# A change to a kernel

A Trainium2 kernel in Tile. Each change is traced through the code before it is run; then its result is given, and at the end why.

## The inputs

From the reference program:

~~~python
D_MODEL = 1024
BATCH = 1
SEQ = 256
DEPTH = 2
N_EVEN = (DEPTH + 1) // 2
N_ODD = DEPTH // 2
EPS = 1e-6
GLA_HEADS = 4
GLA_DK = 64
GLA_DV = 128
GLA_RANK = 16
GLA_TAU = 16.0
GLA_CHUNK = 64
GLA_QK = GLA_HEADS * GLA_DK
GLA_V = GLA_HEADS * GLA_DV
SWA_HEADS = 8
SWA_KV_HEADS = 2
SWA_HEAD_DIM = 64
SWA_GROUP = SWA_HEADS // SWA_KV_HEADS
WINDOW = 128
SWA_BLOCK = 128
SWA_Q = SWA_HEADS * SWA_HEAD_DIM
SWA_KV = SWA_KV_HEADS * SWA_HEAD_DIM
N_BUCKETS = 32
MAX_DISTANCE = 128
IN_SPLITS = (GLA_QK, GLA_QK, GLA_V, GLA_V, GLA_RANK, SWA_Q, SWA_KV, SWA_KV)
IN_COLS = GLA_QK + GLA_QK + GLA_V + GLA_V + GLA_RANK + SWA_Q + SWA_KV + SWA_KV
MIX_OUT = GLA_V + SWA_Q
POOL_WINDOWS = (2, 4, 8, 16)
POOL_GROUP = D_MODEL // 4
D_FF = 4 * D_MODEL
DEPTH_2 = 1
PLE_DIM = 256
MOBA_HEADS = 8
MOBA_HEAD_DIM = D_MODEL // 16
MOBA_WIDTH = MOBA_HEADS * MOBA_HEAD_DIM
MOBA_BLOCK = 256
MOBA_TOPK = 3
MOBA_Q_CHUNK = 64
RET_HEADS = 4
RET_HEAD_DIM = D_MODEL // 8
RET_CHUNK = 256
def setup_inputs(seed=0):
    out = dict(first_inputs(seed))
    for name, value in second_inputs(seed + 1).items():
        if name != "x":
            out[name + "_2"] = value
    return out
def setup_inputs(seed=0):
    import zlib
    import numpy as np
    out = dict(_drawn_inputs(seed))
    spreads = {}
    factors = {'gla_b_gate': 6.075,
     'gla_norm_w': 5.666,
     'attn_sinks': 8.0,
     'attn_norm_2': 3.161,
     'ret_norm_2': 7.448,
     'ffn_norm_2': 11.904,
     'conv_b_2': 31.371,
     'ple_norm_2': 200.0,
     'final_norm_2': 23.822,
     'p_2': 8.0,
     'w_ple_2': 8.0,
     'w_ple_gate_2': 8.0}
    for name, (base, spread) in spreads.items():
        noise = np.random.default_rng([zlib.crc32(name.encode()), seed]).standard_normal(out[name].shape)
        drawn = base * np.exp(spread * noise) if base else spread * noise
        out[name] = __import__('jax').numpy.asarray(drawn.astype(out[name].dtype))
    for name, factor in factors.items():
        out[name] = (out[name] * factor).astype(out[name].dtype)
    return out
~~~

## The kernel

This version passes the check below. Parts that the changes do not touch are left out, as marked.

~~~python
from contextlib import ExitStack
import numpy as np
import concourse.bass as bass
import concourse.tile as tile
from concourse import mybir
from concourse.masks import make_identity
from concourse._compat import with_exitstack
F32 = mybir.dt.float32
F32R = mybir.dt.float32r
BF16 = mybir.dt.bfloat16
I32 = mybir.dt.int32
AF = mybir.ActivationFunctionType
ALU = mybir.AluOpType
AX = mybir.AxisListType
P = 128
S = 256
D = 1024
KC = 8
# ... lines 19 to 28 left out
def bform(w, nper=2 * P):
    k, n = w.shape
    u = n // nper
    return w.reshape(k // P, P, u, nper).transpose(2, 1, 0, 3).reshape(u, P, (k // P) * nper)
# ... lines 33 to 52 left out
def constants():
# ... lines 54 to 66 left out
    sm = np.ones((P, 2 * S), np.float32)
# ... lines 68 to 77 left out
    dec = np.where(t >= 0, np.exp(log_g[None, :, None] * np.maximum(t, 0)), 0.0) * P ** -0.5
    out["decay"] = dec.reshape(P, 4 * 2 * P).astype(np.float32)
# ... lines 80 to 86 left out
def pack(inputs):
# ... lines 88 to 113 left out
    gq, gk, gv, gg, glr, sq, sk, sv = (
        w[:, :256], w[:, 256:512], w[:, 512:1024], w[:, 1024:1536], w[:, 1536:1552], w[:, 1552:2064], w[:, 2064:2192], w[:, 2192:2320],
    )
    sqh = sq.reshape(D, 2, 4, 64).transpose(0, 2, 1, 3).reshape(D, 512)
    out["wa"] = kform(np.concatenate([gv, gg], axis=1), 2)
    out["wb"] = kform(np.concatenate([gq, gk, sk, sv, sqh[:, :128], glr, np.zeros((D, 112), np.float32)], axis=1), 2)
    out["wsq1"] = bform(sqh[:, 128:256], P)[0]
    out["wsq2"] = bform(sqh[:, 256:512])[0]
# ... lines 122 to 125 left out
    out["w1"] = np.stack([bform(a["mlp_w1"][l]) for l in range(2)])
    out["w2"] = np.stack([kform(a["mlp_w2"][l], 2) for l in range(2)])
# ... lines 128 to 130 left out
    out["w_qk"] = np.concatenate([bform(mq), bform(mk), bform(rq), bform(rk)], axis=0)
# ... lines 132 to 134 left out
    out["w_ug"] = bform(ug.reshape(D, 22 * 256))
# ... lines 136 to 143 left out
class Job:
    def __init__(self, load, parts):
        self.load, self.parts = load, list(parts)
# ... lines 147 to 158 left out
class Net:
    E = 4
    R = 4
    def __init__(self, ctx, tc, a, out):
# ... lines 163 to 168 left out
        self.hp = pool("acts", 2)
# ... lines 170 to 173 left out
        self.bgq = []
# ... lines 175 to 178 left out
    def by_hand(self):
        return self.tc.manual_schedule(engines={mybir.EngineType.DVE, mybir.EngineType.Activation})
    def table(self, name="natural_log_exp_and_others"):
        self.tc.keep_in_program_order(self.nc.scalar.preload_act_table_set(name))
# ... lines 183 to 185 left out
    def g(self, shape, name="g", dtype=F32):
        n = int(np.prod(shape[1:]))
        assert n <= (2048 if dtype == BF16 else 1024)
        t = self.gp.tile([shape[0], n], dtype, tag="g", name=self.name(name))
        if len(shape) == 2:
            return t
        if len(shape) == 3:
            return t.rearrange("p (a b) -> p a b", a=shape[1])
        return t.rearrange("p (a b c) -> p a b c", a=shape[1], b=shape[2])
    def sm(self, n, name="s"):
        return self.tp.tile([P, 16], F32, tag="sm", name=self.name(name))[:, :n]
    def bank(self, name="bk"):
        return self.wkp.tile([P, 512], F32, tag="wk", name=self.name(name))
    def accs(self):
        return [self.accp.tile([P, D], F32, tag="acc", name=self.name("acc")) for _ in range(2)]
    def dma(self, out, in_):
        self.nc.sync.dma_start(out, in_)
    def col(self, name, i=None):
        at, n = COL[name]
        return self.colpack[:, at : at + n] if i is None else self.colpack[:, at + i : at + i + 1]
# ... lines 206 to 209 left out
    def bg(self, n=1, ahead=1):
        for _ in range(n):
            if not self.bgq:
                return
            for j in self.bgq[:ahead]:
                j.fetch()
            self.bgq[0].parts.pop(0)()
            if not self.bgq[0].parts:
                self.bgq.pop(0)
    def prefetch(self, ahead):
        for j in self.bgq[:ahead]:
            j.fetch()
    def take(self, job, ahead=1):
        while job in self.bgq:
            self.bg(1, ahead)
        return job.w
# ... lines 226 to 233 left out
    def split(self, hi, lo, src):
        self.nc.scalar.copy(hi, src)
# ... lines 236 to 241 left out
    def unit_halves(self, raws, k):
        tile = lambda s: self.wp.tile([P, HALF], F32R, tag="half", name=self.name(s))
        parts = [(raw, tile("hi"), tile("lo")) for raw in raws]
        upper = lambda r, h, l: lambda: self.nc.scalar.copy(h, r)
# ... lines 246 to 253 left out
    def mm3(self, out, l, r, start, stop):
        mm = self.nc.tensor.matmul
        mm(out, l[0], r[0], start=start, stop=False, skip_group_check=True)
        mm(out, l[1], r[0], start=False, stop=False, skip_group_check=True)
        mm(out, l[0], r[1], start=False, stop=stop, skip_group_check=True)
    def aform(self, out, xT, w, tb, ks, first, last, c0=0):
        n = out.shape[-1]
        ts = slice(tb * P, tb * P + P)
        for i, (kx, kw) in enumerate(ks):
            for c in range(0, n, 512):
                e = min(n, c + 512)
                self.mm3(
                    out[:, c:e],
                    (xT[0][:, kx, ts], xT[1][:, kx, ts]),
# ... lines 268 to 271 left out
    def bform(self, out, xT, w, c, ks, first, last):
        for i, (kx, kw) in enumerate(ks):
            self.mm3(
                out,
                w.chunk(kw, c, c + P),
                (xT[0][:, kx, :], xT[1][:, kx, :]),
                first and i == 0,
                last and i == len(ks) - 1,
            )
    def acts(self, name="hT"):
        return (
            self.hp.tile([P, KC, S], F32R, tag="hh", name=self.name(name)),
            self.hp.tile([P, KC, S], F32R, tag="hl", name=self.name(name)),
        )
    def rsig(self, out, ms, scale, eps):
        t = self.sm(int(np.prod(out.shape[1:])), "ln")
        if len(out.shape) == 3:
            t = t.rearrange("p (a b) -> p a b", a=out.shape[1])
        self.nc.scalar.activation(t, ms, AF.Ln, bias=eps, scale=scale)
        self.nc.scalar.activation(out, t, AF.Exp, scale=-0.5)
    def squares(self, src, vector=False):
        junk = self.g([P, D], "junk")
        t = self.sm(1, "st")
        if vector:
            self.nc.vector.scalar_tensor_tensor(junk, src, 1.0, src, ALU.mult, ALU.mult, accum_out=t)
# ... lines 297 to 299 left out
    def root(self, t):
        r = self.sm(1, "r")
# ... lines 302 to 305 left out
    def diag(self, r):
        t = self.dgp.tile([P, P], F32, tag="dg", name=self.name("dg"))
        self.nc.vector.tensor_scalar_mul(t, self.ident, r)
        return t
    def chain(self, tb, xT, A, B=None, x=None, r=None, how="d"):
# ... lines 311 to 316 left out
        else:
            xn = self.g([P, D], "xn")
            for h in range(2):
# ... lines 320 to 322 left out
                else:
                    nc.scalar.activation(xn[:, hs], x[:, hs], AF.Copy, scale=r)
        def turn(together=False, shared=False):
            splits = []
            for h in range(2):
                b = self.bank("tr").rearrange("p (a b) -> p a b", a=4)
                for i in range(4):
# ... lines 330 to 333 left out
                    else:
                        nc.tensor.transpose(b[:, i], xn[:, at], self.ident)
                v = self.g([P, 4, P], "v")
                if B is None:
                    nc.vector.tensor_mul(v, b, A[:, 4 * h : 4 * h + 4, None].to_broadcast([P, 4, P]))
                else:
                    for i in range(4):
                        kc = 4 * h + i
                        a_, b_ = A[:, kc : kc + 1], B[:, kc : kc + 1]
                        if h and shared:
                            nc.vector.tensor_scalar(v[:, i], b[:, i], a_, b_, op0=ALU.mult, op1=ALU.add)
                        else:
                            nc.scalar.activation(v[:, i], b[:, i], AF.Identity, scale=a_, bias=b_)
                dst = (slice(None), slice(4 * h, 4 * h + 4), slice(tb * P, tb * P + P))
                splits.append(lambda dst=dst, v=v: self.split(xT[0][dst], xT[1][dst], v))
# ... lines 349 to 353 left out
    def update(self, tb, acc, G=None):
# ... lines 355 to 364 left out
    def gated(self, tb, acc, G):
# ... lines 366 to 369 left out
        def add(h):
            x = self.x[tb][:, h * 512 : h * 512 + 512]
            nc.vector.tensor_add(x, x, ts[h])
        return mul, add
    def ada(self, l, j, gscale=None):
# ... lines 375 to 379 left out
        def ss(kc, t, w):
            nc.vector.scalar_tensor_tensor(w, w, 1.0, self.crow, ALU.mult, ALU.mult, accum_out=o.raw[:, t, kc : kc + 1])
        def ab(k0, k1):
            s = slice(k0, k1)
            t = self.sm(k1 - k0, "t")
            nc.vector.tensor_add(t, o.raw[:, 1, s], self.col(f"bsc{l}{j}")[:, s])
            nc.vector.scalar_tensor_tensor(o.A[:, s], t, 1.0, self.col(f"nw{l}{j}")[:, s], ALU.add, ALU.mult)
            nc.vector.tensor_add(o.B[:, s], o.raw[:, 0, s], self.col(f"bsh{l}{j}")[:, s])
# ... lines 388 to 396 left out
        def row_job(key, i, src, bias):
            def load():
                if i == 0:
                    o.acc[key] = self.ap.tile([P, D], F32, tag="acc", name=self.name("racc"))
                    nc.gpsimd.memset(o.acc[key], 0.0)
                    nc.gpsimd.dma_start(o.acc[key][0:1, :], bias)
                job.w = self.fetch(src[i])
            def part(t):
                w = job.w[t]
                kc = 2 * i + t
                nc.vector.scalar_tensor_tensor(o.acc[key], w, self.ccol[:, kc : kc + 1], o.acc[key], ALU.mult, ALU.add)
            job = Job(load, [lambda: part(0), lambda: part(1)])
            return job
        def fin(key, done):
            parts = [self.g([P, D], "gs", F32R) for _ in range(2)]
            self.split(*parts, o.acc[key])
            for h in range(2):
                hs = slice(h * 512, h * 512 + 512)
                b = self.bank("gb")
# ... lines 416 to 418 left out
        def gate_done(hs, b):
# ... lines 420 to 423 left out
            if gscale is None:
                nc.scalar.copy(o.G[:, hs], b)
            else:
                nc.vector.tensor_mul(o.G[:, hs], b, o.gs[:, hs])
        def shift_done(hs, b):
            if hs.start == 0:
                o.Brow = self.g([P, D], "Brow")
            nc.scalar.copy(o.Brow[:, hs], b)
        def scale_done(hs, b):
            if hs.start == 0:
                o.Arow = self.row(self.r_nw10, D, "Arow")
            nc.vector.scalar_tensor_tensor(o.Arow[:, hs], b, 1.0, o.Arow[:, hs], ALU.add, ALU.mult)
        o.acc = {}
        o.ss, o.ab = ss, ab
        rows = lambda key, src, bias: [row_job(key, i, src, bias) for i in range(4)]
# ... lines 439 to 442 left out
        o.g_fin = lambda: fin("g", gate_done)
# ... lines 444 to 446 left out
    def finals(self, accs, xT, units, mid, end, first=True):
        ws = [u() for u, _ in units]
        while self.bgq:
            self.bg()
        for tb in range(2):
            for i, (w, (_, ks)) in enumerate(zip(ws, units)):
                xt = xT(i) if callable(xT) else xT
                self.aform(accs[tb], xt, w, tb, ks, first and i == 0, i == len(units) - 1)
            (end if tb else mid)()
    def tok_split(self, src, xT, kc0, tb, scale=None):
        b = self.bank("mt")
        for i in range(4):
            self.nc.tensor.transpose(b[:, i * P : i * P + P], src[:, i * P : i * P + P], self.ident)
        dst = (slice(None), slice(kc0, kc0 + 4), slice(tb * P, tb * P + P))
        b = b.rearrange("p (a b) -> p a b", a=4)
        if scale is None:
            self.split(xT[0][dst], xT[1][dst], b)
        else:
            hi, lo = xT[0][dst], xT[1][dst]
            self.nc.scalar.activation(hi, b, AF.Identity, scale=scale)
            self.nc.vector.scalar_tensor_tensor(lo, b, scale, hi.bitcast(F32), ALU.mult, ALU.subtract)
    def setup(self):
        nc, a = self.nc, self.a
        cp = self.cp
        self.ident = cp.tile([P, P], F32, name="ident")
        make_identity(nc, self.ident)
# ... lines 473 to 475 left out
        nc.scalar.copy(self.ones_r, ones)
# ... lines 477 to 485 left out
        for tb in range(2):
            t = cp.tile([P, D], F32, name=f"x{tb}")
            self.dma(t, a["x"][tb * P : tb * P + P])
            self.x.append(t)
        nc.scalar.activation(self.crow, self.crow, AF.Silu)
        self.ccol = cp.tile([P, KC], F32, name="ccol")
        nc.scalar.activation(self.ccol, self.col("c"), AF.Silu)
        self.table()
# ... lines 494 to 498 left out
    def scores(self, tb, q, k, bias, nsink, order, fill=0):
# ... lines 500 to 503 left out
        nm = self.sm(8, "nm")
        den = self.sm(8, "den")
        for p0 in range(0, 8, per):
            hh = order[p0 : p0 + per]
            hs = slice(hh[0], hh[-1] + 1, hh[1] - hh[0])
            b = self.bank("sc").rearrange("p (a b) -> p a b", a=per)
            bias(b, hh, nk, lambda h: (q(h, tb), k(h, nk)))
            m = self.sm(per, "m")
# ... lines 512 to 514 left out
            else:
                nc.vector.scalar_tensor_tensor(nm[:, hs], m, -1.0, nsink[:, hs], ALU.mult, ALU.min)
            self.bg(fill, 3)
            for i, h in enumerate(hh):
                nc.scalar.activation(
                    s[(p0 + i) // 4][:, (p0 + i) % 4, :nk], b[:, i], AF.Exp, bias=nm[:, h : h + 1], accum_out=den[:, h : h + 1]
                )
        if nsink is not None:
            es = self.sm(8, "es")
            nc.vector.tensor_sub(es, nm, nsink)
            nc.scalar.activation(es, es, AF.Exp)
            nc.vector.tensor_add(den, den, es)
        rd = self.sm(8, "rd")
        nc.vector.reciprocal(rd, den)
        return s, rd
    def values(self, tb, state, v, order):
        nc = self.nc
        s, rd = state
        pTs = []
        for hg in range(2):
            pT = self.g([P, tb + 1, 4, P], "pT")
            pTs.append(pT)
            for kb in range(tb + 1):
                b = self.bank("pt").rearrange("p (a b) -> p a b", a=4)
                for i in range(4):
                    nc.tensor.transpose(b[:, i], s[hg][:, i, kb * P : kb * P + P], self.ident)
                nc.scalar.copy(pT[:, kb], b)
        def products():
            o = self.bank("o").rearrange("p (h d) -> p h d", h=8)
            for p in range(8):
                h = order[p]
# ... lines 546 to 548 left out
            nc.vector.tensor_mul(ow.rearrange("p (h d) -> p h d", h=8), o, rd[:, :, None].to_broadcast([P, 8, 64]))
            return ow
        return products
    def hybrid_start(self, ad):
# ... lines 553 to 567 left out
        jobs += self.bgq
        self.bgq = jobs
# ... lines 570 to 575 left out
        xT = self.acts("h0")
# ... lines 577 to 579 left out
        for tb in range(2):
            nc.vector.tensor_scalar_mul(xn[tb], self.x[tb], rs[tb])
        def turn(h):
            for tb in range(2):
                b = self.bank("tr")
                for i in range(4):
                    kc = 4 * h + i
                    nc.tensor.transpose(b[:, i * P : i * P + P], xn[tb][:, kc * P : kc * P + P], self.ident)
                nc.scalar.copy(xnT[h][:, :, tb * P : tb * P + P], b.rearrange("p (a b) -> p a b", a=4))
        def mod(kc):
            job = self.bgq.pop(0)
            assert job is mods[kc]
            for t in range(2):
                ad.ss(kc, t, job.w[t])
            self.prefetch(4)
            ad.ab(kc, kc + 1)
            v = self.g([P, S], "v")
            nc.scalar.activation(
                v, xnT[kc // 4][:, kc % 4], AF.Identity, scale=ad.A[:, kc : kc + 1], bias=ad.B[:, kc : kc + 1]
            )
            nc.scalar.copy(xT[0][:, kc], v)
            return lambda: nc.vector.tensor_sub(xT[1][:, kc], v, xT[0][:, kc].bitcast(F32))
        def weights(job, low):
            assert self.bgq.pop(0) is job
# ... lines 604 to 607 left out
            self.prefetch(4)
            return job.w
        def upper(job):
            job.upper[0]()
            job.upper[1]()
        turn(0)
        accs = self.accs()
        low = mod(0)
        upper(was[0])
        wa = weights(was[0], low)
        turn(1)
        b = self.bank("rb")
        nc.tensor.matmul(b[:8, :384], rb, oh, start=True, stop=True)
        rbd = self.g([8, 384], "rbd")
        nc.scalar.copy(rbd, b[:8, :384])
        scr = self.dp.tile([8, 384], F32, name="scr")
        banks = [self.bank("fm").rearrange("p (a b) -> p a b", a=2) for _ in range(4)]
        for i in range(4):
            if i:
                low = mod(2 * i)
                upper(was[i])
                low2 = mod(2 * i + 1)
                upper(wbs[i])
                low()
                wa = weights(was[i], low2)
            for tb in range(2):
                self.aform(accs[tb], xT, wa, tb, [(2 * i, 0)], i == 0, False)
            low = None
            if i == 0:
                low = mod(1)
                upper(wbs[0])
            wb = weights(wbs[i], low)
            for tb in range(2):
                self.aform(accs[tb], xT, wa, tb, [(2 * i + 1, 1)], False, i == 3)
            if i == 1:
                self.dma(scr, rbd)
                o.sink = self.row(self.r_sink, 8, "sink")
            if i == 2:
                o.wg = self.g([16, S], "wg")
                self.dma(o.wg, a["gla_wg"])
                o.smask = self.g([P, 512], "smask")
                self.dma(o.smask, a["smask"])
                o.cmask = self.cp.tile([P, P], I32, name="cmask")
                self.dma(o.cmask, a["cmask"])
                o.flip = self.cp.tile([P, P], F32, name="flip")
                self.dma(o.flip, a["flip"])
                o.bias = [self.g([P, 4, S], "bias") for _ in range(2)]
# ... lines 655 to 660 stand in the diff
                    o.glr = self.cp.tile([16, S], F32, name="glr")
                    nc.scalar.copy(o.glr, banks[3][:16, 1])
                    o.sq = self.g([P, 4, S], "sq")
                    nc.scalar.activation(o.sq[:, 0], banks[3][:, 0], AF.Copy, scale=0.125)
                if i == 3 and f == 4:
                    for t in range(2):
                        nc.tensor.matmul(banks[3][:, t], o.wg[:, t * P : t * P + P], o.glr, start=True, stop=True)
        nc.vector.tensor_scalar_mul(o.sink, o.sink, -1.0)
        o.xT, o.accs, o.banks = xT, accs, banks
        return o
    def hybrid(self, ad, nxt, mid, end):
        nc, a = self.nc, self.a
        jsq = [self.unit_job(a["wsq1"], KC, 1024), self.unit_job(a["wsq2"], KC)]
        jwo = [self.unit_job(a["w_out"][u], 2) for u in range(4)]
        g, m = ad.g_jobs(), nxt.s_jobs()
        self.bgq = jsq + g[:2] + jwo[:2] + g[2:] + jwo[2:] + m
        with self.tc.manual_schedule(engines={mybir.EngineType.DVE, mybir.EngineType.Activation, mybir.EngineType.SP}):
            o = self.hybrid_start(ad)
        xT, accs0, banks = o.xT, o.accs, o.banks
# ... lines 680 to 749 stand in the diff
                lambda h, tb: sq[half(h), h % 4, tb * P : tb * P + P],
                lambda h, nk: skT[half(h), 0, :nk],
                window,
                sink,
                order,
                fill,
# ... lines 756 to 774 stand in the diff
                hp = slice(hf * 64, hf * 64 + 64)
                b = self.bank("at")[:, :S].rearrange("p (h i) -> p h i", h=2)
# ... lines 777 to 785 stand in the diff
                hp, blk = (h % 2) * 64, h // 2
                nc.tensor.matmul(
                    b[hp : hp + 64, blk], ke[ps, c // 2, blk, hp : hp + 64], gv[ps, c // 2, h * P : h * P + P], start=True, stop=True
                )
            t = self.g([P, 2, P], "st")
            if c == 0:
                nc.vector.tensor_copy(t, b)
# ... lines 793 to 803 stand in the diff
            ss = self.sm(4, "ss").rearrange("p (a b) -> p a b", a=2)
            cs_ = [c for c in (2 * tb, 2 * tb + 1) if c > 0]
            os_ = []
            for hf in range(2):
                hp = slice(hf * 64, hf * 64 + 64)
                o = self.bank("og")[:, :S].rearrange("p (h e) -> p h e", h=2)
                os_.append(o)
                for blk in range(2):
                    h = 2 * blk + hf
                    nc.tensor.matmul(o[:, blk], aT[:, hf, blk], gv[:, tb, h * P : h * P + P], start=True, stop=False, skip_group_check=True)
# ... lines 814 to 820 stand in the diff
            self.bg(fill, 3)
            r = self.sm(4, "r").rearrange("p (a b) -> p a b", a=2)
            self.rsig(r, ss, 1.0 / P, self.eps)
            g4 = gw[:, tb].rearrange("p (a b e) -> p a b e", a=2, b=2)
            for hf in range(2):
                for blk in range(2):
                    nc.vector.scalar_tensor_tensor(
# ... lines 828 to 863 stand in the diff
        end(accs)
    def pooling(self, ad):
        nc, a = self.nc, self.a
        o = Ada()
        pT = self.acts("pl")
        band = [self.g([P, 2, 4, P], "band"), self.g([P, 1, 4, P], "band")]
        src = a["band"].rearrange("p (b g t) -> p b g t", b=3, g=4)
        self.dma(band[0], src[:, :2])
        self.dma(band[1], src[:, 2:])
        ht = []
        def load():
            upper, lower, o.w = self.unit_halves(self.fetch(a["pool_w"]), 8)
            o.acc = self.accs()
            for f in upper:
                f()
            def rest():
                for f in lower:
                    f()
            return rest
        halves = [slice(i * 512, i * 512 + 512) for i in range(2)]
        def scaled(tb):
            h = self.g([P, D], "ht")
            ht.append(h)
            for hs in halves:
                nc.vector.tensor_mul(h[:, hs], self.x[tb][:, hs], ad.Arow[:, hs])
        def norm(tb, r):
            for hs in halves:
                nc.vector.scalar_tensor_tensor(ht[tb][:, hs], ht[tb][:, hs], r, ad.Brow[:, hs], ALU.mult, ALU.add)
        def pool(tb):
            ts = slice(tb * P, tb * P + P)
            bs = [self.bank("pl").rearrange("p (a b) -> p a b", a=4) for _ in range(2)]
            for src in range(tb + 1):
                for kc in range(8):
                    f, g = slice(kc * P, kc * P + P), kc // 2
                    m = band[0][:, tb, g] if src == tb else band[1][:, 0, g]
                    nc.tensor.matmul(
                        bs[kc // 4][:, kc % 4], ht[src][:, f], m, start=src == 0 and kc % 4 == 0, stop=src == tb, skip_group_check=True
                    )
            def split(i):
                ks = slice(4 * i, 4 * i + 4)
                self.split(pT[0][:, ks, ts], pT[1][:, ks, ts], bs[i])
            return split
        def mix(tb):
            for g in range(4):
                self.aform(o.acc[tb][:, g * S : g * S + S], pT, o.w, tb, [(k, k) for k in (2 * g, 2 * g + 1)], True, True)
        o.load, o.scaled, o.norm, o.pool, o.mix = load, scaled, norm, pool, mix
        return o
    def entry(self, srcs, xT):
        nc = self.nc
        allk = [(k, k) for k in range(KC)]
# ... lines 914 to 931 left out
        def run(tb, post=None, between=None):
            n = len(srcs)
            t = self.g([P, n, S], "tok")
            tok.append(t)
            for u, w in enumerate(o.ws):
                if between and tb == 0 and u == n - 1:
                    between()
                b = self.bank("en")
                self.aform(b[:, :S], xT, w, tb, allk, True, True)
                nc.scalar.copy(t[:, u], b[:, :S])
# ... lines 942 to 947 left out
        def fin(u, post):
            b = self.bank("et")
            for f in range(2):
                for tb in range(2):
                    c = f * S + tb * P
                    nc.tensor.transpose(b[:, c : c + P], tok[tb][:, u, f * P : f * P + P], self.ident)
# ... lines 954 to 956 left out
    def mlp(self, l, xT, en, mid, end):
        nc, a = self.nc, self.a
        allk = [(k, k) for k in range(KC)]
        E, R = self.E, self.R
# ... lines 961 to 968 left out
        def up(u):
            w = self.unit(a["w1"][l, u], KC)
            b = self.bank("up")
            for f in range(2):
                self.bform(b[:, f * S : f * S + S], xT, w, f * P, allk, True, True)
            return b
        first = []
        en.run(1, post, lambda: first.append(up(E)))
        accs = None
        down = lambda d: self.unit(a["w2"][l, d], 2)
        ks = [(0, 0), (1, 1)]
        for u in range(E, 16):
# ... lines 981 to 987 left out
            self.bg(3 + d % 2 if l == 0 else 4)
# ... lines 989 to 991 left out
    def mixer2_entry(self, xT):
# ... lines 993 to 998 left out
        def run(tb, between=None):
            for u in range(4):
                if between and u == 3:
                    between()
                self.aform(o.accs[tb], xT, o.ws[u], tb, [(2 * u, 0), (2 * u + 1, 1)], u == 0, u == 3)
            nc.scalar.copy(o.mv[:, tb], o.accs[tb][:, :512])
# ... lines 1005 to 1007 left out
    def mixer2(self, xT, en, mid, end):
        nc, a = self.nc, self.a
        allk = [(k, k) for k in range(KC)]
# ... lines 1011 to 1016 left out
        nc.scalar.copy(dist, t)
        t = self.g([P, 8, P], "slopes")
        self.dma(t, a["slopes"].rearrange("p (h q) -> p h q", h=8))
        nc.scalar.copy(slopes, t)
        def project(dst, i, j, scale=1.0):
            w = self.unit(a["w_qk"][2 * i + j], KC)
            b = self.bank("qk").rearrange("p (a b) -> p a b", a=2)
            for f in range(2):
                self.bform(b[:, f], xT, w, f * P, allk, True, True)
            nc.scalar.activation(dst[:, 2 * j : 2 * j + 2], b, AF.Copy, scale=scale)
# ... lines 1027 to 1031 left out
        mT = self.acts("m2")
        half = lambda h: slice((h % 2) * 64, (h % 2) * 64 + 64)
        def alibi(b, hh, nk, qk):
            for i, h in enumerate(hh):
                nc.tensor.matmul(b[:, i], *qk(h), start=True, stop=False, skip_group_check=True)
                nc.tensor.matmul(b[:, i], slopes[:, h], dist[:, S - nk :], start=False, stop=True, skip_group_check=True)
        order = [0, 2, 4, 6, 1, 3, 5, 7]
        def m_scores(tb):
            return self.scores(
# ... lines 1041 to 1045 left out
                order,
            )
        def m_values(tb, st):
            ow = self.values(tb, st, lambda h, kb: mv[:, kb, h * 64 : h * 64 + 64], order)()
            self.tok_split(ow, mT, 0, tb)
        rq, rk = self.g([P, 4, S], "rq"), self.g([P, 4, S], "rk")
        dec = self.g([P, 4, S], "dec")
        self.dma(dec, a["decay"].rearrange("p (h t) -> p h t", h=4))
        s0 = m_scores(0)
        project(rq, 2, 0)
        m_values(0, s0)
        s1 = m_scores(1)
        project(rq, 2, 1)
        project(rk, 3, 0)
        m_values(1, s1)
# ... lines 1061 to 1063 left out
        for hg in range(2):
            b = self.bank("rs").rearrange("p (a b) -> p a b", a=2)
# ... lines 1066 to 1068 left out
            nc.vector.tensor_mul(p0[:, 2 * hg : 2 * hg + 2], b, dec[:, 2 * hg : 2 * hg + 2])
        p1 = self.g([P, 4, P], "p1")
        b = self.bank("rs").rearrange("p (a b) -> p a b", a=4)
        for h in range(4):
            nc.tensor.matmul(b[:, h], rk[:, h, P:], rq[:, h, P:], start=True, stop=True)
        nc.vector.tensor_mul(p1, b, dec[:, :, :P])
        ws = [self.unit(a["w_rg"][u], 4) for u in range(2)]
        gw = self.g([P, 2, 512], "rgw")
        def gate(tb):
            b = self.bank("rg")
            for u in range(2):
                self.aform(b, xT, ws[u], tb, [(4 * u + k, k) for k in range(4)], u == 0, u == 1)
            nc.scalar.activation(gw[:, tb], b, AF.Silu)
            nc.vector.tensor_mul(gw[:, tb], gw[:, tb], rn)
        def retention(tb):
            o = self.bank("ro").rearrange("p (h e) -> p h e", h=4)
# ... lines 1085 to 1090 left out
            for h in range(4):
                st = self.sm(6, "bn")
                nc.vector.bn_stats(st, o[:, h])
                nc.vector.bn_aggr(mvr[:, h], st)
            r = self.sm(4, "r")
            self.rsig(r, mvr[:, :, 1], 1.0, self.gn_eps)
            orr = self.g([P, 512], "orr")
            for h in range(4):
                nc.vector.tensor_scalar(
                    orr[:, h * P : h * P + P], o[:, h], mvr[:, h, 0:1], r[:, h : h + 1], op0=ALU.subtract, op1=ALU.mult
                )
            nc.vector.tensor_mul(orr, orr, gw[:, tb])
# ... lines 1103 to 1105 left out
        self.table()
        rets = [retention(0), retention(1)]
        accs = self.accs()
        for tb in range(2):
            self.tok_split(rets[tb], mT, 4, tb)
        units = [(lambda u=u: self.unit(a["w_out_2"][u], 2), [(2 * u, 0), (2 * u + 1, 1)]) for u in range(4)]
        self.finals(accs, mT, units, lambda: mid(accs), lambda: end(accs))
    def ffn(self, xT, en, mid, end):
        nc, a = self.nc, self.a
        allk = [(k, k) for k in range(KC)]
        sT = [None] * 11
        def post(j, b):
            up, gt = b[:, :S], b[:, S:]
            u = self.g([P, S], "u")
            nc.scalar.activation(u, up, AF.Identity, bias=self.col("cb", j), scale=self.col("cw2", j))
            nc.vector.scalar_tensor_tensor(u[:, 1:], up[:, : S - 1], self.col("cw1", j), u[:, 1:], ALU.mult, ALU.add)
            nc.vector.scalar_tensor_tensor(u[:, 2:], up[:, : S - 2], self.col("cw0", j), u[:, 2:], ALU.mult, ALU.add)
# ... lines 1123 to 1129 left out
        def up(j):
            w = self.unit(a["w_ug"][j], KC)
            b = self.bank("up")
            for f in range(2):
                self.bform(b[:, f * S : f * S + S], xT, w, f * P, allk, True, True)
            return b
        E, R = 4, 4
        first = []
        self.table("gelu_apprx_tanh_and_others")
        en.run(1, post, lambda: first.append(up(E)))
        accs = None
# ... lines 1141 to 1152 left out
        self.table()
# ... lines 1154 to 1156 left out
    def per_layer(self):
# ... lines 1158 to 1165 left out
        def half(tb):
            for h in range(2):
                hs = slice(h * 512, h * 512 + 512)
                b = self.bank("ple")
                self.aform(b, pT, w, tb, [(0, 0), (1, 1)], True, True, hs.start)
                nc.scalar.copy(out[tb][:, hs], b)
        return out, half
    def run(self):
        nc, a = self.nc, self.a
        self.setup()
        ad = {(l, j): self.ada(l, j, self.r_pool if (l, j) == (1, 0) else None) for l in range(2) for j in range(2)}
        E = self.E
        def link(chain, en, fill=0):
            turn = chain(1)
            en.load()
            def between():
                turn()
                self.bg(fill, 2)
            en.run(0, between=between)
        h1 = self.acts("h1")
        e1 = self.entry([a["w1"][0, u] for u in range(E)], h1)
        def c1(tb, accs):
            self.update(tb, accs[tb], ad[0, 0].G)
            return self.chain(tb, h1, ad[0, 1].A, ad[0, 1].B, how="m")
        d = ad[1, 0]
        def end1(accs):
            fin = lambda f: Job(None, [f])
            self.bgq = (
                ad[0, 1].g_jobs()
                + d.p_jobs()
                + [fin(ad[0, 1].g_fin)]
# ... lines 1197 to 1200 left out
                + ad[1, 1].s_jobs()
                + [fin(d.g_fin)]
            )
            link(lambda tb: c1(tb, accs), e1, 6)
        self.hybrid(ad[0, 0], ad[0, 1], lambda accs: c1(0, accs)(), end1)
        box = {}
        def mid(accs):
            pl = box["pl"] = self.pooling(d)
            with self.by_hand():
                self.update(0, accs[0], ad[0, 1].G)
                sq = self.squares(self.x[0])
                pl.scaled(0)
                r = self.root(sq)
# ... lines 1214 to 1216 left out
        def end(accs):
            pl = box["pl"]
            h3 = box["h3"] = self.acts("h3")
            e3 = box["e3"] = self.entry([a["w1"][1, u] for u in range(E)], h3)
            e3.fetch()
            G, A, B = d.G, ad[1, 1].A, ad[1, 1].B
            with self.by_hand():
                e3.upper(0)
                mul, add = self.gated(1, accs[1], ad[0, 1].G)
# ... lines 1226 to 1231 left out
                add(0)
                add(1)
                sq = self.squares(self.x[1])
                pl.scaled(1)
                r = self.root(sq)
                e3.upper(1)
                mul, add = self.gated(0, pl.acc[0], G)
# ... lines 1239 to 1241 left out
                add(0)
                split = pl.pool(1)
                split(0)
                add(1)
                split(1)
                pl.mix(1)
                sq = self.squares(self.x[0])
                e3.lower(0, 0)
                turn = self.chain(0, h3, A, B, self.x[0], self.root(sq), "d")
                e3.lower(0, 1)
                e3.upper(2)
                e3.lower(1, 0)
                turn(True, True)
                e3.lower(1, 1)
                mul, add = self.gated(1, pl.acc[1], G)
                mul(0)
                mul(1)
                e3.lower(2)
                e3.upper(3)
                add(0)
                add(1)
                sq = self.squares(self.x[1])
                e3.lower(3)
                turn = self.chain(1, h3, A, B, self.x[1], self.root(sq), "d")
            e3.run(0, between=turn)
        self.mlp(0, h1, e1, mid, end)
        self.bgq = ad[1, 1].g_jobs() + [Job(None, [lambda: None, ad[1, 1].g_fin])]
        def c4(tb, accs):
            self.update(tb, accs[tb], ad[1, 1].G)
# ... lines 1271 to 1277 left out
            rr = self.sm(1, "rr")
            nc.vector.scalar_tensor_tensor(rr, q, r, r, ALU.mult, ALU.mult)
            r2 = self.sm(1, "r2")
            self.rsig(r2, rr, 1.0 / D, self.eps)
            nc.vector.tensor_mul(r2, r2, r)
            turn = self.chain(tb, box["h4"], self.col("attn"), None, y, r2, how="s")
            nc.vector.tensor_scalar_mul(x, y, r)
            return turn
        def mid4(accs):
            box["h4"] = self.acts("h4")
# ... lines 1288 to 1290 left out
        self.mlp(1, box["h3"], box["e3"], mid4, lambda accs: link(lambda tb: c4(tb, accs), box["e4"]))
        def c5(tb, accs):
            self.update(tb, accs[tb])
            return self.chain(tb, box["h5"], self.col("ffn"), how="m")
        def mid5(accs):
            box["h5"] = self.acts("h5")
# ... lines 1297 to 1304 left out
        def c6(tb, accs):
            self.update(tb, accs[tb])
            return self.chain(tb, box["h6"], self.col("ple"), how="s")
        def mid6(accs):
            box["h6"] = self.acts("h6")
            box["fin2"] = self.row(self.r_fin2, D, "fin2")
            c6(0, accs)()
        def end6(accs):
            ws = [self.unit(a["w_pg"][u], 2) for u in range(4)]
            class Gate:
                def __init__(g, tb, at, n):
                    g.tb, g.n, g.hs = tb, n, slice(at, at + n)
                    g.b = self.bank("pg")[:, :n]
# ... lines 1318 to 1322 left out
                def add(g):
# ... lines 1324 to 1331 left out
            def out(tb, o, ss):
                t, r = self.sm(1, "t"), self.sm(1, "r")
                nc.vector.tensor_reduce(t, ss, axis=AX.X, op=ALU.add)
                self.rsig(r, t, 1.0 / D, self.eps)
                for h in range(2):
# ... lines 1337 to 1339 left out
                    else:
                        nc.scalar.activation(o[:, hs], o[:, hs], AF.Copy, scale=r)
# ... lines 1342 to 1344 left out
            with self.by_hand():
                os_ = [self.g([P, D], "o") for _ in range(2)]
                ss = [self.sm(2, "ss"), self.sm(3, "ss")]
                self.table("sigmoid_and_others")
                g0[0].sigmoid()
                g0[0].add()
# ... lines 1351 to 1354 left out
                g0[1].add()
                g0[1].sums(ss[0][:, 1:2])
                g0[1].scaled(os_[0])
                self.table()
                out(0, os_[0], ss[0])
                self.table("sigmoid_and_others")
# ... lines 1361 to 1363 left out
                g1[0].add()
# ... lines 1365 to 1367 left out
                g1[1].add()
                g1[2].sigmoid()
                self.table()
                sums(1)
                g1[2].add()
# ... lines 1373 to 1393 left out
~~~

## The check

Each version is built for the chip and then run in the instruction-level simulator with its race detector on. The run must end, and the outputs must be finite and agree with the reference within bounds. A version can fail by a data race, a semaphore race, a deadlock, NaN or inf, wrong values, a read of memory that it has not written, or a refusal by the build. The simulator fills memory that was never written with NaN and refuses most reads of bytes that still belong to an earlier tile. Tile gives a tile its slot at its first write; tiles of one tag take their slots in the order in which the code first writes them, while other ready work may be reordered; a deadlock over slots is found when the kernel is built.

## Change 1, to the kernel above

~~~diff
--- before.py
+++ after.py
@@ -655,6 +655,12 @@
                 for t in range(2):
                     by_query = bass.AP(tensor=scr.tensor, offset=scr.offset + 4 * t * 384, ap=[[1, P], [384, 4], [1, S]])
                     self.dma(o.bias[t], by_query)
+            if i == 3:
+                o.gw = self.g([P, 2, 512], "gw")
+                self.table("silu_and_others")
+                for tb in range(2):
+                    nc.scalar.activation(o.gw[:, tb], accs[tb][:, 512:], AF.Silu)
+                self.table()
             for f in (7, 6, 5, 4, 3, 2, 1, 0):
                 self.bform(banks[f // 2][:, f % 2], xT, wb, f * P, [(2 * i, 0), (2 * i + 1, 1)], i == 0 and f % 2 == 1, i == 3)
                 if i == 3 and f == 6:
@@ -680,70 +686,31 @@
         wg, smask, cmask, sink, flip, bias = o.wg, o.smask, o.cmask, o.sink, o.flip, o.bias
         allk = [(k, k) for k in range(KC)]
         sq, lg = o.sq, banks[3]
-        w1 = self.take(jsq[0], 3)
+        gw = o.gw
+        gv = self.g([P, 2, 512], "gv")
         skT = self.g([P, 2, S], "skv")
-        nc.scalar.copy(skT, banks[2])
         az = self.g([P, 2, S], "az")
         la = self.g([P, 2, S], "la")
-        gv = self.g([P, 2, 512], "gv")
-        gw = self.g([P, 2, 512], "gw")
-        for tb in range(2):
-            nc.vector.tensor_copy(gv[:, tb], accs0[tb][:, :512])
-        w2 = self.take(jsq[1], 3)
-        for b in range(2):
-            nc.scalar.activation(az[:, b], lg[:, b], AF.Abs, bias=self.col("bg", b))
-            nc.vector.tensor_scalar(la[:, b], lg[:, b], self.col("bg", b), 0.0, op0=ALU.add, op1=ALU.min)
-        nc.scalar.activation(az, az, AF.Exp, scale=-1.0)
-        nc.scalar.activation(az, az, AF.Ln, bias=1.0)
-        self.bg(2, 3)
-        nc.vector.tensor_sub(la, la, az)
+        cs = self.g([P, 2 * S], "cs")
+        k_sb = self.g([P, 2, S], "gk")
+        q_sb = self.g([P, 2, S], "gq")
+        e1, e2, e3f = (self.g([P, 2 * S], f"e{i}") for i in (1, 2, 3))
         flat = lambda t: t.rearrange("p a b -> p (a b)")
-        cs = self.g([P, 2 * S], "cs")
-        nc.vector.tensor_tensor_scan(cs, smask, flat(la), 0.0, ALU.mult, ALU.add)
-        k_sb = self.g([P, 2, S], "gk")
-        nc.scalar.copy(k_sb, banks[1])
-        q_sb = self.g([P, 2, S], "gq")
-        nc.scalar.activation(q_sb, banks[0], AF.Copy, scale=0.125)
-        b = self.bank("sq")
-        self.bform(b[:, :S], xT, w1, 0, allk, True, True)
-        b2 = self.bank("sq").rearrange("p (a b) -> p a b", a=2)
-        for f in range(2):
-            self.bform(b2[:, f], xT, w2, f * P, allk, True, True)
-        cs8 = cs.rearrange("p (c t) -> p c t", c=8)
-        e3 = self.g([P, 8, 64], "e3")
-        nc.vector.tensor_sub(e3, cs8[:, :, 63:64].to_broadcast([P, 8, 64]), cs8)
-        e1 = self.g([P, 2 * S], "e1")
-        e2 = self.g([P, 2 * S], "e2")
-        nc.scalar.activation(e2, cs, AF.Exp, scale=-1.0 / 16)
-        nc.scalar.activation(e1, cs, AF.Exp, scale=1.0 / 16)
-        nc.scalar.activation(e3, e3, AF.Exp, scale=1.0 / 16)
-        dec = self.sm(8, "dec")
-        nc.scalar.activation(dec, cs8[:, :, 63], AF.Exp, scale=1.0 / 16)
-        nc.scalar.activation(sq[:, 1], b[:, :S], AF.Copy, scale=0.125)
-        self.bg(1, 3)
-        nc.vector.tensor_mul(e2, e2, flat(k_sb))
-        nc.vector.tensor_mul(e1, e1, flat(q_sb))
-        e3f = e3.rearrange("p c t -> p (c t)")
-        nc.vector.tensor_mul(e3f, e3f, flat(k_sb))
-        self.table("silu_and_others")
-        for tb in range(2):
-            nc.scalar.activation(gw[:, tb], accs0[tb][:, 512:], AF.Silu)
-        self.table()
-        nc.scalar.activation(sq[:, 2:4], b2, AF.Copy, scale=0.125)
-        self.bg(2, 3)
-        qt = e1.rearrange("p (a b) -> p a b", a=2)
-        kt = e2.rearrange("p (a b) -> p a b", a=2)
+        chunks = lambda t: t.rearrange("p (c t) -> p c t", c=8)
+        sv = self.g([P, 2, P], "sv")
+        ke = self.g([P, 2, 2, P], "ke")
+        mT = self.acts()
         aTs = []
         for tb in range(2):
             aTs.append(self.g([P, 2, 2, P], "aT"))
             nc.gpsimd.memset(aTs[tb].rearrange("p a b c -> p (a b c)"), 0.0)
         half = lambda h: slice((h // 4) * 64, (h // 4) * 64 + 64)
+        order = list(range(8))
         def window(b, hh, nk, qk):
             for i, h in enumerate(hh):
                 nc.tensor.matmul(b[:, i], *qk(h), start=i == 0, stop=False, skip_group_check=True)
             r = bias[hh[0] // 4][:, hh[0] % 4 : hh[-1] % 4 + 1, S - nk : S]
             nc.tensor.matmul(b, flip, r, start=False, stop=True, skip_group_check=True)
-        order = list(range(8))
         def win_scores(tb, fill):
             return self.scores(
                 tb,
@@ -756,19 +723,7 @@
             )
         def win_values(tb, st):
             return self.values(tb, st, lambda h, kb: sv[:, kb, half(h)], order)
-        sv = self.g([P, 2, P], "sv")
-        b = self.bank("sv")
-        for tb in range(2):
-            nc.tensor.transpose(b[:, tb * P : tb * P + P], skT[:, 1, tb * P : tb * P + P], self.ident)
-        nc.scalar.copy(sv, b[:, :S].rearrange("p (a b) -> p a b", a=2))
-        mT = self.acts("m0")
-        ke = self.g([P, 2, 2, P], "ke")
-        b = self.bank("ke").rearrange("p (t a f) -> p t a f", t=2, a=2)
-        for tb in range(2):
-            for blk in range(2):
-                nc.tensor.transpose(b[:, tb, blk], e3f[:, blk * S + tb * P : blk * S + tb * P + P], self.ident)
-        nc.scalar.copy(ke, b)
-        s0 = win_scores(0, 1)
+        qt, kt = (t.rearrange("p (a b) -> p a b", a=2) for t in (e1, e2))
         def within(tb):
             ts = slice(tb * P, tb * P + P)
             for hf in range(2):
@@ -777,9 +732,8 @@
                 for blk in range(2):
                     nc.tensor.matmul(b[:, blk], kt[hp, blk, ts], qt[hp, blk, ts], start=True, stop=True)
                 nc.vector.copy_predicated(aTs[tb][:, hf], cmask[:, None, :].to_broadcast([P, 2, P]), b)
-        within(0)
-        st = [None]
-        for c in range(3):
+        states = [None]
+        def state(c):
             b = self.bank("ds")[:, :S].rearrange("p (a e) -> p a e", a=2)
             ps = slice((c % 2) * 64, (c % 2) * 64 + 64)
             for h in range(4):
@@ -793,11 +747,9 @@
             else:
                 for blk in range(2):
                     nc.vector.scalar_tensor_tensor(
-                        t[:, blk], st[c][:, blk], dec[:, blk * 4 + c : blk * 4 + c + 1], b[:, blk], ALU.mult, ALU.add
+                        t[:, blk], states[c][:, blk], dec[:, blk * 4 + c : blk * 4 + c + 1], b[:, blk], ALU.mult, ALU.add
                     )
-            st.append(t)
-            self.bg(1, 3)
-        within(1)
+            states.append(t)
         def outputs(tb, fill):
             aT = aTs[tb]
             og = self.g([P, 2, 2, P], "og")
@@ -814,7 +766,7 @@
                     for c in cs_:
                         cp_ = slice((c % 2) * 64, (c % 2) * 64 + 64)
                         nc.tensor.matmul(
-                            o[cp_, blk], qt[hp, blk, c * 64 : c * 64 + 64], st[c][hp, blk], start=False, stop=c == cs_[-1], skip_group_check=True
+                            o[cp_, blk], qt[hp, blk, c * 64 : c * 64 + 64], states[c][hp, blk], start=False, stop=c == cs_[-1], skip_group_check=True
                         )
                 for blk in range(2):
                     nc.scalar.activation(og[:, blk, hf], o[:, blk], AF.Square, accum_out=ss[:, blk, hf : hf + 1])
@@ -828,36 +780,85 @@
                         og[:, blk, hf], os_[hf][:, blk], r[:, blk, hf : hf + 1], g4[:, blk, hf], ALU.mult, ALU.mult
                     )
             return og.rearrange("p a b e -> p (a b e)")
-        ow0 = win_values(0, s0)
-        s1 = win_scores(1, 1)
-        accs = self.accs()
-        og0 = outputs(0, 1)
-        self.bg(1, 3)
-        ow0 = ow0()
-        self.tok_split(og0, mT, 0, 0, self.col("gnw"))
-        self.bg(1, 3)
-        self.tok_split(ow0, mT, 4, 0)
         ws = []
         def product(tb, u):
             if tb == 0:
                 ws.append(self.take(jwo[u], 3))
             self.aform(accs[tb], mT, ws[u], tb, [(2 * u, 0), (2 * u + 1, 1)], u == 0, u == 3)
-        product(0, 0)
-        og1 = outputs(1, 2)
-        self.bg(2, 3)
-        product(0, 1)
-        ow1 = win_values(1, s1)
-        self.bg(2, 3)
-        product(0, 2)
-        self.tok_split(og1, mT, 0, 1, self.col("gnw"))
-        self.bg(2, 3)
-        ow1 = ow1()
-        product(0, 3)
-        self.tok_split(ow1, mT, 4, 1)
-        self.bg(2, 3)
-        while self.bgq:
+        with self.by_hand():
+            w1 = self.take(jsq[0], 3)
+            for tb in range(2):
+                nc.vector.tensor_copy(gv[:, tb], accs0[tb][:, :512])
+            w2 = self.take(jsq[1], 3)
+            for b in range(2):
+                nc.scalar.activation(az[:, b], lg[:, b], AF.Abs, bias=self.col("bg", b))
+                nc.vector.tensor_scalar(la[:, b], lg[:, b], self.col("bg", b), 0.0, op0=ALU.add, op1=ALU.min)
+            nc.scalar.activation(az, az, AF.Exp, scale=-1.0)
+            nc.scalar.activation(az, az, AF.Ln, bias=1.0)
+            nc.scalar.copy(skT, banks[2])
+            nc.scalar.copy(k_sb, banks[1])
             self.bg(1, 3)
-        ad.g_fin()
+            nc.vector.tensor_sub(la, la, az)
+            nc.vector.tensor_tensor_scan(cs, smask, flat(la), 0.0, ALU.mult, ALU.add)
+            nc.scalar.activation(q_sb, banks[0], AF.Copy, scale=0.125)
+            b = self.bank("sq")
+            self.bform(b[:, :S], xT, w1, 0, allk, True, True)
+            b2 = self.bank("sq").rearrange("p (a b) -> p a b", a=2)
+            for f in range(2):
+                self.bform(b2[:, f], xT, w2, f * P, allk, True, True)
+            nc.vector.tensor_sub(chunks(e3f), chunks(cs)[:, :, 63:64].to_broadcast([P, 8, 64]), chunks(cs))
+            nc.scalar.activation(e2, cs, AF.Exp, scale=-1.0 / 16)
+            nc.scalar.activation(e1, cs, AF.Exp, scale=1.0 / 16)
+            nc.scalar.activation(e3f, e3f, AF.Exp, scale=1.0 / 16)
+            dec = self.sm(8, "dec")
+            nc.scalar.activation(dec, chunks(cs)[:, :, 63], AF.Exp, scale=1.0 / 16)
+            self.bg(1, 3)
+            nc.vector.tensor_mul(e2, e2, flat(k_sb))
+            nc.vector.tensor_mul(e1, e1, flat(q_sb))
+            nc.vector.tensor_mul(e3f, e3f, flat(k_sb))
+            nc.scalar.activation(sq[:, 1], b[:, :S], AF.Copy, scale=0.125)
+            self.bg(2, 3)
+            b = self.bank("sv")
+            for tb in range(2):
+                nc.tensor.transpose(b[:, tb * P : tb * P + P], skT[:, 1, tb * P : tb * P + P], self.ident)
+            nc.scalar.copy(sv, b[:, :S].rearrange("p (a b) -> p a b", a=2))
+            nc.scalar.activation(sq[:, 2:4], b2, AF.Copy, scale=0.125)
+            within(0)
+            b = self.bank("ke").rearrange("p (t a f) -> p t a f", t=2, a=2)
+            for tb in range(2):
+                for blk in range(2):
+                    nc.tensor.transpose(b[:, tb, blk], e3f[:, blk * S + tb * P : blk * S + tb * P + P], self.ident)
+            nc.scalar.copy(ke, b)
+            s0 = win_scores(0, 1)
+            within(1)
+            for c in range(3):
+                state(c)
+                self.bg(1, 3)
+            ow0 = win_values(0, s0)
+            s1 = win_scores(1, 1)
+            accs = self.accs()
+            og0 = outputs(0, 1)
+            self.bg(1, 3)
+            ow0 = ow0()
+            self.tok_split(og0, mT, 0, 0, self.col("gnw"))
+            self.bg(1, 3)
+            self.tok_split(ow0, mT, 4, 0)
+            product(0, 0)
+            og1 = outputs(1, 2)
+            self.bg(2, 3)
+            product(0, 1)
+            ow1 = win_values(1, s1)
+            self.bg(2, 3)
+            product(0, 2)
+            self.tok_split(og1, mT, 0, 1, self.col("gnw"))
+            self.bg(2, 3)
+            ow1 = ow1()
+            product(0, 3)
+            self.tok_split(ow1, mT, 4, 1)
+            self.bg(2, 3)
+            while self.bgq:
+                self.bg(1, 3)
+            ad.g_fin()
         mid(accs)
         for u in range(4):
             product(1, u)
~~~

### Trace

1. Hunks, in order.
 - Hunk 1: at `i == 3` of `hybrid_start`, `o.gw` (tag "g") is allocated and two Silu activations read `accs[tb][:, 512:]`, between two `self.table` calls.
 - Hunk 2: `gw = o.gw`. The tiles gv, skT, az, la, cs, gk, gq, e1, e2, e3, sv, ke (all tag "g") and `mT` are declared first, the `aT` memsets move ahead, and the compute lines are removed.
 - Hunk 3: the sv, ke and s0 blocks are removed, and `qt, kt` become views of e1 and e2.
 - Hunks 4 to 6: the state loop becomes `state(c)`, and `st` becomes `states`.
 - Hunk 7: the whole sequence, banks "sq", "sv", "at", "ke", "sc", "ds", "pt", "og", "o", "mt" and `g_fin` included, runs inside `self.by_hand()`.

2. Gate moved early. Are the accumulators complete? The line `self.aform(accs[tb], xT, wa, tb, [(2 * i + 1, 1)], False, i == 3)` runs for both `tb` before the new block, with last true at i = 3. `wa` is `np.concatenate([gv, gg], axis=1)`, so columns 512 to 1023 are the gate, as in the removed lines. Nothing later writes `accs`. The columns lie in another 2 KiB bank than `[:, :512]`, which DVE later copies into `gv`. No read precedes its data.

3. Activation tables. Silu runs after `self.table("silu_and_others")`, then `self.table()` restores natural_log_exp. The Trainium skill's ScalarE activation page says a function missing from the active set gives wrong values without a fault, which is normally prevented by a load put before every activation that needs one; so order matters for the number of loads. `hybrid_start` runs under `manual_schedule` with Activation listed, so the two Silu calls stay between the loads. What follows on that engine in `hybrid` is Copy, Abs, Exp, Ln, Identity and Square. The removed block took its own pair of table calls with it, so no Silu is left behind. Exp and Ln have their set.

4. Names and Python scope. `state(c)` uses `dec`, and `product` uses `accs`; both are assigned inside the `with` before the first call, and closures look them up at call time. `states` replaces `st` in the scan step and in `outputs`, where `states[c]` with c in 1..3 needs indices 1, 2, 3: three calls of `state` append exactly those to `[None]`. `e3f` is [P, 512]; `chunks` views it as 8 by 64, the shape of the old `e3`. `qt` and `kt` are views made before the bytes are written, but every read follows `tensor_mul(e1, ...)` and `tensor_mul(e2, ...)`.

5. First writers.
 - `skT` is copied from `banks[2]` before the "sv" transposes; `k_sb` and `q_sb` before the three multiplies.
 - `sq[:, 0]` is written in `hybrid_start`, and `sq[:, 1]` and `sq[:, 2:4]` before `win_scores(0, 1)`.
 - `aTs` are cleared by GpSimd before `copy_predicated`.
 - `sv` precedes `win_values`, and `ke` precedes `state(0)`.
 - `within(0)` now precedes `ke`; it needs only e1, e2, `cmask` and aT.
 No unwritten read appears.

6. PSUM work banks. How many are needed? The four "fm" banks are live on entry, so the pool holds at least four. Each is released before "sq" in code order: `lg` by Abs and the add/min, `banks[2]` by skT, `banks[1]` by k_sb, `banks[0]` by q_sb. Next come sq, sq2, sv, then two "at" banks. sq is released by `sq[:, 1]`, and sv and sq2 by the two Activation lines before `within(0)`, so at most three are live. `win_scores(1, 1)` uses banks with two heads each, each freed by its Exp before a fifth is required. `outputs` holds two "og". Four slots are enough.

7. Could by_hand order close a cycle on tag "g"? DVE and Activation now follow code order, so a wait can only be for ever if the live count in code order exceeds the slots; the pool size is left out. The passing version gives a comparison. At its `s1` writes these are live in code order: bias 2, gw, sq, gv, skT, e1, aT 2, sv, states 3, pT 2, s1 2, which is 17. The s1 tiles are first written in code before `ow0()` takes the bank whose matmuls free pT, so in code order pT and s1 overlap.

8. New counts. At e1: bias 2, gw, sq, aT 2, gv, skT, k_sb, cs, q_sb, e 3 = 14. At `cs`: smask, bias 2, gw, sq, aT 2, gv, la, skT, k_sb, cs = 12. At the third state: bias 2, gw, sq, gv, skT, e1, aT 2, sv, ke, s0 2, states 3 = 16, e2 having been released by `within(1)`. At s1 again 17. Earlier aT and gw raise the early part but never above the old maximum. In `hybrid_start`, gw joins smask, wg, bias 2 and short-lived v tiles, well below it.

9. Accumulators and weights. `accs = self.accs()` takes the PSUM pair after `gv` and `gw` have read `accs0`, so its wait is for earlier instructions. w1 and w2 are read by "sq" matmuls after one `bg` call where there were two before, so no later unit is split sooner. The four w_out units stay live together until `product(1, u)`, as the old sequence also required through `ws`. Fetches run ahead by 3, with slots released by earlier `bg` parts. No part sits behind its own consumer.

10. Small tiles. `dec` lives from its Exp to `state(2)`, across `win_scores(0, 1)`, as before: the old s0 also ran between its write and its last use. The long-lived `rd` of s0 overlaps s1 in both orders. The count does not grow there.

11. Accumulation flags and operands. `window`, `within`, `outputs` and `product` keep their start/stop lines. The "ds" and "at" matmuls are single start/stop products, so cleared written-bits harm no open sum. In `outputs`, the `aT` product with start precedes the state products; two heads share one bank, and the second start could clear bits of the first. Is that changed? The sequence head 0 start, head 0 states, head 1 start, head 1 states is untouched, and head 0 has finished adding before head 1 starts within TensorE's issue order. The PSUM page states that matmuls complete in program order and that clearing touches bits, not data. That closes the question. New operands are SBUF or single-PSUM reads on DVE and Activation; GpSimd touches only SBUF.

12. Tail. `ad.g_fin()` now sits in the manual region after `while self.bgq`, so its row accumulator is complete; `mid(accs)` then reads G. The order is preserved.

13. Weighing. No wrong value or unwritten read was found. The riskiest new point is in-order DVE and Activation with the moved slots; the count of 17 at s1, equal to that of the old sequence in code order, likely closes it as far as printed lines go. The early Silu read of `accs[tb][:, 512:]` is closed by `i == 3` as the last accumulation. The forecast is a pass, with residual risk in slot counts left out.

Verdict before the run: it passes the check (chance of passing: 84 in 100).

### Result

The version passed the check.

## Why change 1 passed

A near version read memory that it had not written, or went out of bounds:

~~~text
RuntimeError: Attempt to read data for sbuf tensor hT_143_749 (id: 160) accessed memory that's uninitialized
~~~

From that version to this one:

~~~diff
--- before.py
+++ after.py
@@ -843,5 +843,5 @@
             self.tok_split(og0, mT, 0, 0, self.col("gnw"))
             self.bg(1, 3)
-            self.tok_split(ow0, mT, 1, 0)
+            self.tok_split(ow0, mT, 4, 0)
             product(0, 0)
             og1 = outputs(1, 2)
@@ -855,5 +855,5 @@
             ow1 = ow1()
             product(0, 3)
-            self.tok_split(ow1, mT, 1, 1)
+            self.tok_split(ow1, mT, 4, 1)
             self.bg(2, 3)
             while self.bgq:
~~~

The place that the near version breaks is the filling of `mT` by chunks. `tok_split` writes four chunks: `dst = (slice(None), slice(kc0, kc0 + 4), ...)`. With `self.tok_split(og0, mT, 0, 0, self.col("gnw"))` filling 0 to 3 and `self.tok_split(ow0, mT, 4, 0)` filling 4 to 7, all eight chunks of the first token block are written. The pair for `og1` and `ow1` does the same for the second block. `product(tb, u)` reads `(2 * u, 0), (2 * u + 1, 1)`, so u = 2 and 3 need chunks 4 to 7. Product 0 reads only chunks 0 and 1, which are written by then.

The near version differs only in that argument, 1 for 4. Its writes then cover 0 to 3 and 1 to 4: chunks 1 to 3 are overwritten and 5 to 7 stay unwritten. `product(0, 2)` is the first to need one of these, chunk 5. The message names `hT_143_749`, and hunk 2's `mT = self.acts()` takes the default name `hT`, so the tensor is a half of `mT`. The message names no chunk and no instruction; chunk 5 is likely. The rule that decides, that every chunk a matmul reads must have been written, comes from the code's indices and the message.

On a chip. No chip run of this version is shown, and a pass in the simulator leaves that open.

The trace in hindsight. The forecast was right, but no step checks the chunks of `mT`: step 5 lists first writers without it. Step 13 rested the pass on slot counts.

Steps 7 and 8, "17": heads 2 and 3 are the last to read `bias[0]`, before the second s1 tile's first write, so the count in code order is 16; `by_hand` does not list TensorE, so even that is not forced. Step 8, "= 16" at the third state: the "ds" matmuls that last read `ke` come before that write, so 15.

Step 9, "after one `bg` call where there were two before": there was one call, `self.bg(2, 3)`; two parts became one.

The pass settles that the slots suffice, since a deadlock over slots is found when the kernel is built. Steps 9 and 10 leaned on pool sizes left out; step 6 took a lower bound and step 7 a count in code order from the printed code.

To carry over. When a change moves the fills of a tile that several products read in chunks, list the chunk range that each fill writes and compare it with the chunks that each product reads.
